# A change to a kernel

A Trainium2 kernel in Tile. Each change is traced through the code before it is run; then its result is given, and at the end why.

## The inputs

From the reference program:

~~~python
D_MODEL = 1024
BATCH = 1
SEQ = 1024
DEPTH = 1
N_MIXERS = 2
FNET_GROUPS = 8
FNET_GROUP_DIM = D_MODEL // FNET_GROUPS
DIFF_HEADS = 8
DK = D_MODEL // (2 * DIFF_HEADS)
DV = 2 * DK
QK_WIDTH = DIFF_HEADS * 2 * DK
V_WIDTH = DIFF_HEADS * DV
Q_BLOCK = 128
ALIBI_MAX_BIAS = 8.0
D_FF = 2816
CONV_WIDTH = 3
LN_EPS = 1e-5
ALPHA = (2.0 * DEPTH) ** 0.25
BETA = (8.0 * DEPTH) ** -0.25
kernel_name = "hybrid_fnet_diffattn_encoder"
_drawn_inputs = setup_inputs
def setup_inputs(seed: int = 0) -> dict:
    key = jax.random.key(seed)
    keys = iter(jax.random.split(key, 64))
    def nrm(shape, scale):
        return jax.random.normal(next(keys), shape, jnp.float32) * scale
    def gain(n):
        return 1.0 + nrm((n,), 0.02)
    d = {}
    d["x"] = nrm((BATCH, SEQ, D_MODEL), 1.0)
    d["c"] = nrm((BATCH, D_MODEL), 1.0)
    def ada(prefix):
        d[prefix + "ada_w"] = nrm((D_MODEL, 6 * D_MODEL), 0.5 * D_MODEL ** -0.5)
        d[prefix + "ada_b"] = nrm((6 * D_MODEL,), 0.01)
    def ln(name):
        d[name + "_g"] = gain(D_MODEL)
        d[name + "_b"] = nrm((D_MODEL,), 0.01)
    def ffn(prefix):
        d[prefix + "ffn_w_up"] = nrm((D_MODEL, 2 * D_FF), BETA * D_MODEL ** -0.5)
        d[prefix + "ffn_conv_w"] = nrm((CONV_WIDTH, 2 * D_FF), CONV_WIDTH ** -0.5)
        d[prefix + "ffn_conv_b"] = nrm((2 * D_FF,), 0.01)
        d[prefix + "ffn_w_down"] = nrm((D_FF, D_MODEL), BETA * D_FF ** -0.5)
    ada("l0_")
    d["l0_fnet_w_out"] = nrm((D_MODEL, D_MODEL), BETA * D_MODEL ** -0.5)
    ln("l0_ln_mix")
    ffn("l0_")
    ln("l0_ln_ffn")
    ada("l1_")
    w_qk = nrm((D_MODEL, 2 * QK_WIDTH), D_MODEL ** -0.5)
    w_v = nrm((D_MODEL, V_WIDTH), BETA * D_MODEL ** -0.5)
    d["l1_attn_w_in"] = jnp.concatenate([w_qk, w_v], axis=1)
    d["l1_attn_lambda_q1"] = nrm((DK,), 0.1)
    d["l1_attn_lambda_k1"] = nrm((DK,), 0.1)
    d["l1_attn_lambda_q2"] = nrm((DK,), 0.1)
    d["l1_attn_lambda_k2"] = nrm((DK,), 0.1)
    d["l1_attn_subln_g"] = gain(DV)
    d["l1_attn_w_out"] = nrm((V_WIDTH, D_MODEL), BETA * V_WIDTH ** -0.5)
    ln("l1_ln_mix")
    ffn("l1_")
    ln("l1_ln_ffn")
    return d
def setup_inputs(seed=0):
    import zlib
    import numpy as np
    out = dict(_drawn_inputs(seed))
    spreads = {}
    factors = {'l0_ada_b': 8.0,
     'l0_ln_mix_g': 7.338,
     'l0_ln_mix_b': 14.852,
     'l0_ffn_conv_b': 64.0,
     'l0_ln_ffn_g': 8.004,
     'l0_ln_ffn_b': 16.336,
     'l0_ffn_w_up': 3.813,
     'l0_ffn_conv_w': 3.782,
     'l0_ffn_w_down': 3.751}
    for name, (base, spread) in spreads.items():
        noise = np.random.default_rng([zlib.crc32(name.encode()), seed]).standard_normal(out[name].shape)
        drawn = base * np.exp(spread * noise) if base else spread * noise
        out[name] = __import__('jax').numpy.asarray(drawn.astype(out[name].dtype))
    for name, factor in factors.items():
        out[name] = (out[name] * factor).astype(out[name].dtype)
    return out
~~~

## The kernel

This version passes the check below.

~~~python
import math
from contextlib import ExitStack
import concourse.bass as bass
import concourse.tile as tile
from concourse import mybir
from concourse._compat import with_exitstack
F32 = mybir.dt.float32
F32R = mybir.dt.float32r
AF = mybir.ActivationFunctionType
ALU = mybir.AluOpType
MS = bass.MemoryType
S = 1024
D = 1024
F = 2816
NB = F // 128
KT = D // 128
ALPHA = 2.0 ** 0.25
EPS = 1e-5
HALF_DC = 0.5 * S / math.sqrt(S * 128.0)
IN_NAMES = (
    "x", "xm", "c", "ada_w", "ada_b", "ada_b2", "w_ab", "w_ny", "mix_g", "mix_b", "w_up", "cw",
    "w_down", "ffn_g", "ffn_b", "dft_seq", "dft_ch", "ny_ch", "ny_mask", "ident",
)
@with_exitstack
def encoder_layer(ctx: ExitStack, tc: tile.TileContext, I, out: bass.AP):
    nc = tc.nc
    act, dve, pool, pe, sp = nc.scalar, nc.vector, nc.gpsimd, nc.tensor, nc.sync
    cp = ctx.enter_context(tc.tile_pool(name="cp", bufs=1))
    sm = ctx.enter_context(tc.tile_pool(name="sm", bufs=6))
    big = ctx.enter_context(tc.tile_pool(name="big", bufs=1))
    dram = ctx.enter_context(tc.tile_pool(name="dram", bufs=1, space=MS.DRAM))
    def slot(i, shape, dt, name):
        return big.tile([128] + list(shape), dt, tag=f"s{i}", name=name)
    x1d = dram.tile([S, D], F32, name="x1d")
    gd = dram.tile([NB, 128, S], F32, name="gd")
    def split(hi, lo, src):
        act.activation(hi, src, AF.Copy)
        dve.tensor_tensor(lo, src, hi, ALU.subtract)
    mhalf = cp.tile([128, 1], F32, name="mhalf")
    pool.memset(mhalf, -0.5)
    ccol = cp.tile([128, KT], F32, name="ccol")
    sp.dma_start(ccol, I["c"])
    pairs = ((0, 4), (2, 6), (1, 5), (3, 7))
    xt = [None] * 8
    for pr in pairs:
        for t in pr[::-1]:
            xt[t] = slot(t, [D], F32, f"x{t}")
            sp.dma_start(xt[t], I["x"][128 * t : 128 * t + 128, :])
    stage_c1 = []
    for i in range(3):
        r = slot(36 + i, [2, 512], F32, f"c1raw{i}")
        sp.dma_start(r, I["dft_seq"][i])
        stage_c1.append(r)
    sel = cp.tile([128, 4, 128], F32, tag="sel", name="sel")
    pool.memset(sel, 0.0)
    for i in range(4):
        pool.memset(sel[32 * i : 32 * i + 1, i, :], 1.0)
    ca = cp.tile([128, KT], F32, name="ca")
    act.activation(ca, ccol, AF.Silu)
    cb = cp.tile([128, KT, 32], F32, name="cb")
    dve.tensor_copy(cb, ca.unsqueeze(2).broadcast_to([128, KT, 32]))
    psA = tc.tile_pool(name="psA", bufs=1, space=MS.PSUM)
    ps = psA.__enter__()
    def bank(i, name, shape=(512,)):
        return ps.tile([128] + list(shape), F32, tag=f"b{i}", name=name)
    mod_r, mod_c = {}, {}
    n_aw = [0]
    def ada_load(sec, part=0, parts=1):
        n = 1024 // parts
        abt = cp.tile([128, 256], F32, tag="abt", bufs=2, name=f"abt{sec}_{part}")
        sp.dma_start(abt[:, : n // 4], I["ada_b"][sec] if parts == 1 else I["ada_b2"][sec, part])
        ws = []
        c0 = 1024 * sec + n * part
        for i in range(KT // parts):
            w = slot((31, 32, 33, 34, 35, 47)[n_aw[0] % (6 if sec < 2 else 3)], [parts, n], F32, f"aw{sec}_{part}_{i}")
            n_aw[0] += 1
            rows = I["ada_w"][128 * parts * i : 128 * parts * (i + 1), c0 : c0 + n]
            sp.dma_start(w, rows.rearrange("(k p) n -> p k n", p=128))
            ws += [w[:, k, :] for k in range(parts)]
        return abt, ws, n // 4, f"{sec}_{part}"
    def ada_mm(sec, loaded, col=None, bk=7):
        abt, ws, q, nm = loaded
        pm = bank(bk, f"ada{nm}", (q,))
        for kt in range(KT):
            for g in range(4):
                pe.matmul(pm[32 * g : 32 * g + 32, :], cb[:, kt, :], ws[kt][:, q * g : q * g + q],
                          start=(kt == 0), stop=(kt == KT - 1), tile_position=(0, 32 * g))
        dve.tensor_tensor(abt[:, :q], pm, abt[:, :q], ALU.add)
        mod_r[sec] = abt
        if col is not None:
            nb_ = q // 128
            pt = bank(7, f"adat{nm}", (nb_, 128))
            for b in range(nb_):
                pe.transpose(pt[:, b, :], abt[:, 128 * b : 128 * b + 128], ident)
            dve.tensor_copy(col.rearrange("p (i b) -> p i b", b=nb_), pt.rearrange("p b (i r) -> p i b r", r=32)[:, :, :, 0])
    def row_bcast(sec, dst, get_bank):
        for h in range(2):
            pb = get_bank(f"bc{sec}_{h}")
            for q in range(2):
                pe.matmul(pb[:, 256 * q : 256 * q + 256], sel[:, 2 * h + q, :], mod_r[sec], start=True, stop=True)
            act.activation(dst[:, 512 * h : 512 * h + 512], pb, AF.Copy)
    SH1, SC1, G1, SH2, SC2, G2 = range(6)
    ident = cp.tile([128, 128], F32, name="ident")
    sp.dma_start(ident, I["ident"])
    sc1 = cp.tile([128, 8], F32, name="sc1")
    sc1r = cp.tile([128, 8], F32, name="sc1r")
    for part in range(2):
        cs = slice(4 * part, 4 * part + 4)
        ada_mm(SC1, ada_load(SC1, part, 2), sc1r[:, cs])
        dve.tensor_scalar(sc1[:, cs], sc1r[:, cs], 1.0, None, ALU.add)
    sh1 = cp.tile([128, 8], F32, name="sh1")
    dch = slot(45, [512], F32, "dch")
    sp.dma_start(dch, I["dft_ch"])
    nyr = slot(44, [8, 128], F32, "nyr")
    sp.dma_start(nyr, I["ny_ch"])
    nym = cp.tile([128, 8], F32, name="nym")
    sp.dma_start(nym, I["ny_mask"])
    ada_mm(SH1, ada_load(SH1), sh1)
    shpm = cp.tile([128, 8, 2], F32, name="shpm")
    for k, sgn in ((0, 1.0), (1, -1.0)):
        dve.tensor_scalar(shpm[:, :, k], sh1, sgn * HALF_DC, None, ALU.mult)
    bh = [slot(8 + 2 * t, [D], F32R, f"bh{t}") for t in range(4)]
    bl = [slot(9 + 2 * t, [D], F32R, f"bl{t}") for t in range(4)]
    eh = [[slot(16 + 4 * t + 2 * q, [D], F32R, f"eh{q}{t}") for t in range(2)] for q in range(2)]
    el = [[slot(17 + 4 * t + 2 * q, [D], F32R, f"el{q}{t}") for t in range(2)] for q in range(2)]
    n_f = [0]
    def fold_split(name, a, b, op, h, l, cs):
        v = slot(39 + n_f[0] % 5, [512], F32, f"f{name}_{cs.start}")
        n_f[0] += 1
        dve.tensor_tensor(v, a[:, cs], b[:, cs], op)
        split(h[:, cs], l[:, cs], v)
    for t, t4 in pairs:
        ve = sm.tile([128, 2], F32, tag="ve2", name=f"vea{t}")
        mu = sm.tile([128, 2], F32, tag="mu2", name=f"mua{t}")
        if t in (0, 2):
            junk = slot(46, [D], F32, f"junk{t}")
            su = sm.tile([128, 2], F32, tag="su2", name=f"sua{t}")
            act.activation(junk, xt[t4], AF.Copy, accum_out=su[:, 0:1])
            dve.tensor_scalar(mu[:, 1:2], su[:, 0:1], -1.0 / D, None, ALU.mult)
            act.activation(junk, xt[t4], AF.Square, bias=mu[:, 1:2], accum_out=su[:, 1:2])
            dve.tensor_scalar(ve[:, 1:2], su[:, 1:2], 1.0 / D, EPS, ALU.mult, ALU.add)
            todo = ((0, t),)
        else:
            todo = ((1, t4), (0, t))
        for i, tt in todo:
            st = sm.tile([128, 2, 6], F32, tag="st", name=f"sta{tt}")
            for q in range(2):
                dve.bn_stats(st[:, q, :], xt[tt][:, 512 * q : 512 * q + 512])
            mv = sm.tile([128, 2], F32, tag="mv", name=f"mva{tt}")
            dve.bn_aggr(mv, st)
            dve.tensor_scalar(ve[:, i : i + 1], mv[:, 1:2], EPS, None, ALU.add)
            dve.tensor_scalar(mu[:, i : i + 1], mv[:, 0:1], -1.0, None, ALU.mult)
        rs = sm.tile([128, 2], F32, tag="rs2", name=f"rsa{t}")
        pool.tensor_tensor(rs, ve, mhalf.broadcast_to([128, 2]), ALU.pow)
        nb = sm.tile([128, 2], F32, tag="nb2", name=f"nba{t}")
        dve.tensor_tensor(nb, mu, rs, ALU.mult)
        act.activation(xt[t4], xt[t4], AF.Identity, scale=rs[:, 1:2], bias=nb[:, 1:2])
        if t == 3:
            dve.tensor_scalar(xt[t], xt[t], rs[:, 0:1], nb[:, 0:1], ALU.mult, ALU.add)
        else:
            act.activation(xt[t], xt[t], AF.Identity, scale=rs[:, 0:1], bias=nb[:, 0:1])
    c1h, c1l = [], []
    for i in range(3):
        h = slot(25 + 2 * i, [2, 512], F32R, f"c1h{i}")
        l = slot(26 + 2 * i, [2, 512], F32R, f"c1l{i}")
        split(h, l, stage_c1[i])
        c1h.append(h)
        c1l.append(l)
    dch_hl = slot(24, [2, 512], F32R, "dch_hl")
    dch_h, dch_l = dch_hl[:, 0], dch_hl[:, 1]
    nyt = slot(48, [8, 128], F32R, "nyt")
    for c0 in (0, 512):
        cs = slice(c0, c0 + 512)
        for t, t4 in pairs:
            fold_split(f"b{t}", xt[t], xt[t4], ALU.subtract, bh[t], bl[t], cs)
        for t, t4 in pairs:
            dve.tensor_tensor(xt[t][:, cs], xt[t][:, cs], xt[t4][:, cs], ALU.add)
        for p in (0, 1):
            for q, op in ((0, ALU.add), (1, ALU.subtract)):
                fold_split(f"e{q}{p}", xt[p], xt[p + 2], op, eh[q][p], el[q][p], cs)
    split(dch_h, dch_l, dch)
    act.activation(nyt, nyr, AF.Copy)
    w_raw = {}
    w_slots = ((35, 46), (47, 6), (25, 26), (27, 28))
    e_slots = (45, 34, 30, 46)
    def w_load(gp):
        a = slot(w_slots[gp][0], [D], F32, f"wa{gp}")
        b = slot(w_slots[gp][1], [D], F32, f"wb{gp}")
        sp.dma_start(a, I["w_ab"][0, :, gp, :])
        sp.dma_start(b, I["w_ab"][1, :, gp, :])
        w_raw[gp] = (a, b)
    g1 = slot(7, [D], F32, "g1")
    ada_mm(G1, ada_load(G1))
    row_bcast(G1, g1, lambda n: bank(7, n))
    w_load(0)
    w_load(1)
    P_t, Q_t = [None] * 4, [None] * 4
    zn = cp.tile([128, 128], F32R, name="zn")
    pool.memset(zn.bitcast(F32), 0.0)
    dcs = cp.tile([128, 8, 2], F32, name="dcs")
    u5 = cp.tile([128, 2, 8], F32R, name="u5")
    pN = bank(6, "pN")
    n_o = [0]
    def hl3(ps_ap, hi_l, lo_l, hi_r, lo_r, first, last):
        pe.matmul(ps_ap, hi_l, hi_r, start=first, stop=False)
        pe.matmul(ps_ap, hi_l, lo_r, start=False, stop=False)
        pe.matmul(ps_ap, lo_l, hi_r, start=False, stop=last)
    def obank(name):
        n_o[0] += 1
        return bank(n_o[0] % 4, name)
    def mm_odd(c):
        cs = slice(128 * c, 128 * c + 128)
        po = obank(f"po{c}")
        for i, t in enumerate((0, 2, 1, 3)):
            hl3(po, bh[t][:, cs], bl[t][:, cs], c1h[t // 2][:, t % 2, :], c1l[t // 2][:, t % 2, :], i == 0, i == 3)
        return po
    def mm_even(c):
        cs = slice(128 * c, 128 * c + 128)
        pv = obank(f"pe{c}")
        for q in range(2):
            fs = slice(256 * q, 256 * q + 256)
            for t in range(2):
                hl3(pv[:, fs], eh[q][t][:, cs], el[q][t][:, cs], c1h[2][:, t, fs], c1l[2][:, t, fs], t == 0, t == 1)
        return pv
    def odd(u):
        return u.rearrange("p (h i r) -> p h i r", h=2, r=2)[:, :, :, 1]
    def even(u):
        return u.rearrange("p (h i r) -> p r h i", h=2, r=4)[:, 0:4:2]
    uv = {}
    LOOK = 1
    pos_ = {c: mm_odd(c) for c in range(LOOK)}
    for c in range(8):
        pv = mm_even(c)
        po = pos_.pop(c)
        uh = slot(2 * (c % 3), [1024], F32R, f"uh{c}")
        ul = slot(2 * (c % 3) + 1, [1024], F32R, f"ul{c}")
        po_v = po.rearrange("p (h i) -> p h i", h=2)
        pv_v = pv.rearrange("p (q h i) -> p q h i", q=2, h=2)
        sc = sc1[:, c : c + 1]
        act.activation(odd(uh), po_v, AF.Identity, scale=sc)
        dve.scalar_tensor_tensor(odd(ul), po_v, sc, odd(uh), ALU.mult, ALU.subtract)
        for q in range(2):
            act.activation(even(uh)[:, q], pv_v[:, q], AF.Identity, scale=sc)
            dve.scalar_tensor_tensor(even(ul)[:, q], pv_v[:, q], sc, even(uh)[:, q], ALU.mult, ALU.subtract)
        dve.scalar_tensor_tensor(dcs[:, c, :], pv[:, 0:256:128], sc, shpm[:, c, :], ALU.mult, ALU.add)
        dve.tensor_copy(uh[:, 0:1], dcs[:, c, 0:1])
        dve.tensor_tensor(ul[:, 0:1], dcs[:, c, 0:1], uh[:, 0:1], ALU.subtract)
        uv[c] = (uh, ul)
        if c + LOOK < 8:
            pos_[c + LOOK] = mm_odd(c + LOOK)
        for k, u in enumerate((uh, ul)):
            pe.matmul(pN, nyt[:, c, :], u[:, 0:512], start=(c == 0 and k == 0), stop=(c == 7 and k == 1))
        if c % 2 == 0:
            continue
        gp = c // 2
        pp = bank(4, f"pp{gp}")
        pq = bank(5, f"pq{gp}")
        for dst, base, rng in ((pp, 0, slice(0, 512)), (pq, 256, slice(512, 1024))):
            for e in range(2):
                uh, ul = uv[2 * gp + e]
                ls = slice(base + 128 * e, base + 128 * e + 128)
                hl3(dst, dch_h[:, ls], dch_l[:, ls], uh[:, rng], ul[:, rng], e == 0, e == 1)
        P_t[gp] = slot(36 + gp, [2, 512], F32R, f"P{gp}")
        Q_t[gp] = slot(40 + gp, [2, 512], F32R, f"Q{gp}")
        split(P_t[gp][:, 0, :], P_t[gp][:, 1, :], pp)
        pool.memset(Q_t[gp][:, :, 0:1].bitcast(F32), 0.0)
        split(Q_t[gp][:, 0, 1:512], Q_t[gp][:, 1, 1:512], pq[:, 1:512])
    w_load(2)
    w_load(3)
    alt = cp.tile([128, 128], F32R, name="alt")
    act.activation(alt, nyt[:, 0, 0:1].broadcast_to([128, 128]), AF.Copy)
    W = {}
    for gp in range(4):
        a, b = w_raw[gp]
        e = slot(e_slots[gp], [D], F32, f"we{gp}")
        pool.tensor_tensor(e, a, b, ALU.add)
        pool.tensor_tensor(a, a, b, ALU.subtract)
        for k, w in ((0, e), (1, a)):
            pool.tensor_tensor(w, w, g1, ALU.mult)
            h = slot(8 + 4 * gp + 2 * k, [D], F32R, f"wh{gp}_{k}")
            l = slot(9 + 4 * gp + 2 * k, [D], F32R, f"wl{gp}_{k}")
            split(h, l, w)
            W[gp, k] = (h, l)
    zt = slot(34, [2, 4, 128], F32R, "zt")
    pool.memset(zt.bitcast(F32), 0.0)
    split(u5[:, 0, :], u5[:, 1, :], dcs[:, :, 1])
    p5 = bank(4, "p5", (4,))
    for e in range(2):
        ls = slice(128 * e, 128 * e + 128)
        hl3(p5, dch_h[:, ls], dch_l[:, ls], u5[:, 0, e::2], u5[:, 1, e::2], e == 0, e == 1)
    split(zt[:, 0, :, 0], zt[:, 1, :, 0], p5)
    p8 = bank(5, "p8", (8,))
    for k in range(2):
        pe.matmul(p8, alt, u5[:, k, :], start=(k == 0), stop=(k == 1))
    n5 = cp.tile([128, 1], F32, name="n5")
    n5j = cp.tile([128, 8], F32, name="n5j")
    dve.scalar_tensor_tensor(n5j, p8, 1.0, nym, ALU.mult, ALU.mult, accum_out=n5)
    nyk = slot(44, [512], F32R, "nyk")
    for dst, src in ((nyk, pN), (zn[:, 0:1], n5)):
        act.activation(dst, src, AF.Copy)
        dve.tensor_tensor(dst[64:72], src[64:72], dst[64:72], ALU.subtract)
    wr = slot(6, [D], F32, "wnr")
    sp.dma_start(wr, I["w_ny"])
    dve.tensor_tensor(wr, wr, g1, ALU.mult)
    wn = slot(24, [D], F32R, "wn")
    act.activation(wn, wr, AF.Copy)
    dve.tensor_tensor(wn[32:40], wr[32:40], wn[32:40], ALU.subtract)
    sh2 = cp.tile([128, 8], F32, name="sh2")
    ada_mm(SH2, ada_load(SH2), sh2)
    sc2 = cp.tile([128, 8], F32, name="sc2")
    sc2r = cp.tile([128, 8], F32, name="sc2r")
    ada_mm(SC2, ada_load(SC2), sc2r)
    dve.tensor_scalar(sc2, sc2r, 1.0, None, ALU.add)
    mixg = slot(47, [D], F32, "mixg")
    sp.dma_start(mixg, I["mix_g"])
    mixb = slot(46, [D], F32, "mixb")
    sp.dma_start(mixb, I["mix_b"])
    h2t = [slot(k, [S], F32, f"h2t{k}") for k in range(KT)]
    def inv_std(ss, name):
        ve = sm.tile([128, 1], F32, tag="ve", name=f"ve_{name}")
        dve.tensor_scalar(ve, ss, 1.0 / D, EPS, ALU.mult, ALU.add)
        rs = sm.tile([128, 1], F32, tag="rs", name=f"rs_{name}")
        pool.tensor_tensor(rs, ve, mhalf, ALU.pow)
        return rs
    for n_t, t in enumerate((1, 2, 3, 0)):
        ts_ = slice(128 * t, 128 * t + 128)
        xr = []
        for m, src in ((0, I["x"]), (1, I["xm"])):
            v = slot(25 + (2 * n_t + m) % 3, [D], F32, f"xr{t}_{m}")
            sp.dma_start(v, src[ts_, :])
            xr.append(v)
        if n_t == 2:
            l_g2 = ada_load(G2)
        s_ = [slot(28 + (2 * n_t + m) % 3, [D], F32, f"s{t}_{m}") for m in range(2)]
        sums = [sm.tile([128, 2], F32, tag=f"sum{m}", name=f"sum{t}_{m}") for m in range(2)]
        for h in range(2):
            hs = slice(512 * h, 512 * h + 512)
            pa = bank((4 * n_t + 2 * h) % 6, f"A{t}_{h}")
            pb = bank((4 * n_t + 2 * h + 1) % 6, f"B{t}_{h}")
            for gp in range(4):
                hl3(pa, P_t[gp][:, 0, ts_], P_t[gp][:, 1, ts_], W[gp, 0][0][:, hs], W[gp, 0][1][:, hs], gp == 0, False)
            pe.matmul(pa, nyk[:, ts_], wn[:, hs], start=False, stop=True)
            for gp in range(4):
                hl3(pb, Q_t[gp][:, 0, ts_], Q_t[gp][:, 1, ts_], W[gp, 1][0][:, hs], W[gp, 1][1][:, hs],
                    gp == 0, gp == 3 and t > 0)
            if t == 0:
                for gp in range(4):
                    hl3(pb, zt[:, 0, gp, :], zt[:, 1, gp, :], W[gp, 0][0][:, hs], W[gp, 0][1][:, hs], False, False)
                pe.matmul(pb, zn, wn[:, hs], start=False, stop=True)
            for m in range(2):
                dve.scalar_tensor_tensor(xr[m][:, hs], xr[m][:, hs], ALPHA, pa, ALU.mult, ALU.add)
                dve.scalar_tensor_tensor(s_[m][:, hs], pb, (-1.0, 1.0)[m], xr[m][:, hs], ALU.mult, ALU.add,
                                         accum_out=sums[m][:, h : h + 1])
        if n_t == 3:
            ada_mm(G2, l_g2, bk=4)
        for m in range(2):
            nm = f"m{t}_{m}"
            x1 = s_[m]
            nmu = sm.tile([128, 1], F32, tag="nmu", name=f"nmu{nm}")
            dve.tensor_scalar(nmu, sums[m][:, 0:1], sums[m][:, 1:2], -1.0 / D, ALU.add, ALU.mult)
            ss = sm.tile([128, 1], F32, tag="ss", name=f"ss{nm}")
            act.activation(xr[m], x1, AF.Square, bias=nmu, accum_out=ss)
            rs = inv_std(ss, nm)
            dve.scalar_tensor_tensor(x1, x1, nmu, mixg, ALU.add, ALU.mult)
            sx = sm.tile([128, 1], F32, tag="sx", name=f"sx{nm}")
            dve.scalar_tensor_tensor(x1, x1, rs, mixb, ALU.mult, ALU.add, accum_out=sx)
            pool.dma_start(x1d[512 * m + 128 * t : 512 * m + 128 * t + 128, :], x1)
            nmu2 = sm.tile([128, 1], F32, tag="nmu2", name=f"nmv{nm}")
            dve.tensor_scalar(nmu2, sx, -1.0 / D, None, ALU.mult)
            hh = slot((35, 48)[m], [D], F32, f"h{nm}")
            ss2 = sm.tile([128, 1], F32, tag="ss2", name=f"st{nm}")
            act.activation(hh, x1, AF.Square, bias=nmu2, accum_out=ss2)
            rs2 = inv_std(ss2, "h" + nm)
            nb = sm.tile([128, 1], F32, tag="nb", name=f"nb{nm}")
            dve.tensor_tensor(nb, nmu2, rs2, ALU.mult)
            act.activation(hh, x1, AF.Identity, scale=rs2, bias=nb)
            for q in range(2):
                pt = bank(6 + q, f"tr{nm}_{q}", (4, 128))
                for b in range(4):
                    k = 4 * q + b
                    pe.transpose(pt[:, b, :], hh[:, 128 * k : 128 * k + 128], ident)
                for b in range(4):
                    k = 4 * q + b
                    if m == 0:
                        parts = [(h2t[k][:, ts_], pt[:, b, :])]
                    elif t == 0:
                        parts = [(h2t[k][:, 512:513], pt[:, b, 0:1]), (h2t[k][:, 897:1024][:, ::-1], pt[:, b, 1:128])]
                    else:
                        parts = [(h2t[k][:, 897 - 128 * t : 1025 - 128 * t][:, ::-1], pt[:, b, :])]
                    for dst, src in parts:
                        if b % 2:
                            act.activation(dst, src, AF.Identity, scale=sc2[:, k : k + 1], bias=sh2[:, k : k + 1])
                        else:
                            dve.tensor_scalar(dst, src, sc2[:, k : k + 1], sh2[:, k : k + 1], ALU.mult, ALU.add)
    T_slots = list(range(8, 24)) + list(range(36, 44)) + [24, 44, 25, 26]
    B = {(kh, ph): [h2t[4 * kh + q][:, 512 * ph : 512 * ph + 512] for q in range(4)] for kh in range(2) for ph in range(2)}
    ops = {}
    def t_op(name, n, pieces):
        hi, lo = [], []
        for i in range(2):
            h = slot(T_slots[4 * n + 2 * i], [2, 512], F32R, f"T{name}h{i}")
            l = slot(T_slots[4 * n + 2 * i + 1], [2, 512], F32R, f"T{name}l{i}")
            for q in range(2):
                split(h[:, q, :], l[:, q, :], pieces[2 * i + q])
                hi.append(h[:, q, :])
                lo.append(l[:, q, :])
        ops[name] = (hi, lo)
    def comb(name, x, y, op, sl):
        out_ = []
        for i in range(2):
            v = slot(sl + i, [2, 512], F32, f"{name}_{i}")
            for q in range(2):
                pool.tensor_tensor(v[:, q, :], x[2 * i + q], y[2 * i + q], op)
                out_.append(v[:, q, :])
        return out_
    cw = cp.tile([128, NB, 2, 4], F32, name="cw")
    sp.dma_start(cw, I["cw"])
    raws = {}
    def up_load(j):
        sl = (45, 27) if j == 0 else ((29, 30) if j % 2 else (27, 28))
        raws[j] = []
        for q in range(2):
            r = slot(sl[q], [4, 256], F32, f"wu{j}_{q}")
            sp.dma_start(r, I["w_up"][j, q])
            raws[j].append(r)
    up_load(0)
    up_load(1)
    raw0 = raws[0]
    a0 = {}
    for n, (kh, v) in enumerate(((0, 0), (0, 1), (1, 0), (1, 1))):
        o = slot(T_slots[24 + n], [2, 4, 128], F32R, f"a0_{n}")
        split(o[:, 0], o[:, 1], raw0[kh][:, :, 128 * v : 128 * v + 128])
        a0[kh, v] = o
    t_op("B11", 0, B[0, 0])
    t_op("B21", 1, B[1, 0])
    t_op("B12", 5, B[0, 1])
    t_op("B22", 2, B[1, 1])
    psA.__exit__(None, None, None)
    psb = ctx.enter_context(tc.tile_pool(name="psB", bufs=8, space=MS.PSUM))
    def gated(j, u_v, u_g):
        tv = []
        for v, u in ((0, u_v), (1, u_g)):
            tt = slot(3 + (2 * j + v) % 3, [S], F32, f"t{j}_{v}")
            w = cw[:, j, v, :]
            act.activation(tt, u, AF.Identity, scale=w[:, 1:2], bias=w[:, 3:4])
            dve.scalar_tensor_tensor(tt[:, 1:S], u[:, 0 : S - 1], w[:, 0:1], tt[:, 1:S], ALU.mult, ALU.add)
            dve.scalar_tensor_tensor(tt[:, 0 : S - 1], u[:, 1:S], w[:, 2:3], tt[:, 0 : S - 1], ALU.mult, ALU.add)
            tv.append(tt)
        act.activation(tv[1], tv[1], AF.Gelu)
        gg = u_g
        dve.tensor_tensor(gg[:, 0:513], tv[0][:, 0:513], tv[1][:, 0:513], ALU.mult)
        dve.tensor_tensor(gg[:, 513:1024][:, ::-1], tv[0][:, 513:1024], tv[1][:, 513:1024], ALU.mult)
        pool.dma_start(gd[j], gg)
    u0 = []
    acc0 = {}
    for ph in range(2):
        for v in range(2):
            acc = psb.tile([128, 512], F32, tag="x", name=f"x0_{ph}{v}")
            for kh in range(2):
                o = a0[kh, v]
                th, tl = ops[("B11", "B12", "B21", "B22")[2 * kh + ph]]
                for kt in range(4):
                    hl3(acc, o[:, 0, kt, :], o[:, 1, kt, :], th[kt], tl[kt], kh == 0 and kt == 0, kh == 1 and kt == 3)
            acc0[ph, v] = acc
    T1 = comb("T1", B[0, 1], B[0, 0], ALU.subtract, 31)
    T2 = comb("T2", B[1, 1], T1, ALU.subtract, 33)
    t_op("T2", 4, T2)
    t_op("T1", 3, T1)
    T3 = comb("T3", B[1, 1], B[0, 1], ALU.subtract, 31)
    T4 = comb("T4", T2, B[1, 0], ALU.subtract, 46)
    t_op("T3", 5, T3)
    t_op("T4", 6, T4)
    for v in range(2):
        u = slot(v, [S], F32, f"u0_{v}")
        for ph in range(2):
            act.activation(u[:, 512 * ph : 512 * ph + 512], acc0[ph, v], AF.Copy)
        u0.append(u)
    gated(0, u0[0], u0[1])
    A_slots = [33, 34, 35, 45, 46, 47, 48]
    for j in range(1, NB):
        if j > 1:
            up_load(j)
        raw = raws[j]
        A11, A21 = raw[0][:, :, 0:128], raw[0][:, :, 128:256]
        A12, A22 = raw[1][:, :, 0:128], raw[1][:, :, 128:256]
        S12 = slot(31, [2, 4, 128], F32, f"S12_{j}")
        S34 = slot(32, [2, 4, 128], F32, f"S34_{j}")
        S1, S2, S3, S4 = S12[:, 0], S12[:, 1], S34[:, 0], S34[:, 1]
        pool.tensor_tensor(S1, A21, A22, ALU.add)
        pool.tensor_tensor(S2, S1, A11, ALU.subtract)
        pool.tensor_tensor(S3, A11, A21, ALU.subtract)
        pool.tensor_tensor(S4, A12, S2, ALU.subtract)
        def product(n, a, tname):
            o = slot(A_slots[n], [2, 4, 128], F32R, f"a{j}_{n}")
            split(o[:, 0], o[:, 1], a)
            acc = psb.tile([128, 512], F32, tag="x", name=f"x{j}_{n}")
            th, tl = ops[tname]
            for kt in range(4):
                hl3(acc, o[:, 0, kt, :], o[:, 1, kt, :], th[kt], tl[kt], kt == 0, kt == 3)
            return acc
        if j == NB - 1:
            g2 = slot(27, [D], F32, "g2")
            row_bcast(G2, g2, lambda n: psb.tile([128, 512], F32, tag="x", name=n))
        p12 = slot(6, [2, 512], F32, f"p12_{j}")
        u34 = slot(7, [2, 512], F32, f"u34_{j}")
        p1, u2, u3, u4 = p12[:, 0], p12[:, 1], u34[:, 0], u34[:, 1]
        uv_ = slot((2 * j) % 3, [S], F32, f"uv{j}")
        ug_ = slot((2 * j + 1) % 3, [S], F32, f"ug{j}")
        x = product(0, A11, "B11")
        act.activation(p1, x, AF.Copy)
        x = product(1, S2, "T2")
        dve.tensor_tensor(u2, x, p1, ALU.add)
        x5 = product(2, S1, "T1")
        dve.tensor_tensor(u4, x5, u2, ALU.add)
        x = product(3, A12, "B21")
        dve.tensor_tensor(uv_[:, 0:512], x, p1, ALU.add)
        x = product(4, S3, "T3")
        dve.tensor_tensor(u3, x, u2, ALU.add)
        dve.tensor_tensor(ug_[:, 512:], x5, u3, ALU.add)
        x = product(5, S4, "B22")
        dve.tensor_tensor(uv_[:, 512:], x, u4, ALU.add)
        x = product(6, A22, "T4")
        dve.tensor_tensor(ug_[:, 0:512], u3, x, ALU.subtract)
        gated(j, uv_, ug_)
    NK = NB // 2
    PAIRS = [(k, min(2, NK - k)) for k in range(0, NK, 2)]
    NP = len(PAIRS)
    T_n = [T_slots[4 * n : 4 * n + 4] for n in range(7)]
    bq = {
        (0, 0): T_n[0] + T_n[4][:2],
        (1, 0): T_n[4][2:] + T_n[3],
        (0, 1): T_n[1] + T_n[5][:2],
        (1, 1): T_n[5][2:] + T_n[2],
    }
    Bq = {}
    n_g = [0]
    raw_g, Sg = {}, {}
    def w_load(kh, nh, i, slots=None):
        k, n = PAIRS[i]
        w = slot((slots or bq[kh, nh])[i], [n, 512], F32, f"wd{kh}{nh}_{k}{'r' if slots else ''}")
        r0 = 128 * (NK * kh + k)
        sp.dma_start(w, I["w_down"][r0 : r0 + 128 * n, 512 * nh : 512 * nh + 512].rearrange("(k p) n -> p k n", p=128))
        Bq[kh, nh, i] = w
    def g_load(mh, kh, i, dst=None):
        k, n = PAIRS[i]
        n_g[0] += dst is None
        g = dst if dst is not None else slot((33, 34, 47, 48)[n_g[0] % 4 - 1], [n, 512], F32, f"gr{n_g[0]}")
        k0 = NK * kh + k
        sp.dma_start(g, gd[k0 : k0 + n, :, 512 * mh : 512 * mh + 512].rearrange("k p c -> p k c"))
        return g
    def sub(eng, d, x, y):
        eng.tensor_tensor(d, x, y, ALU.subtract)
        return d
    def load(p, i):
        if p == 1:
            w_load(0, 0, i)
            raw_g[p, i] = g_load(0, 0, i)
        elif p == 2:
            w_load(1, 0, i)
            raw_g[p, i] = g_load(0, 1, i)
        elif p == 5:
            w_load(0, 1, i)
            Sg[i] = slot(bq[1, 0][i], [PAIRS[i][1], 512], F32, f"Sg{i}")
            g_load(1, 0, i, Sg[i])
            raw_g[p, i] = g_load(1, 1, i)
        elif p == 6:
            w_load(1, 1, i)
            raw_g[p, i] = g_load(0, 0, i)
        elif p == 7:
            raw_g[p, i] = (g_load(0, 0, i), g_load(1, 0, i, slot(bq[1, 0][i], [PAIRS[i][1], 512], F32, f"gA21_{i}")))
        elif p == 3:
            raw_g[p, i] = g_load(0, 1, i)
        else:
            w_load(1, 0, i, bq[1, 1])
            raw_g[p, i] = g_load(1, 1, i, slot(bq[1, 0][i], [PAIRS[i][1], 512], F32, f"gA22_{i}"))
    def comb(p, i):
        r = raw_g.pop((p, i))
        B = {(kh, nh): Bq.get((kh, nh, i)) for kh in range(2) for nh in range(2)}
        we = dve if i % 2 else pool
        if p == 1:
            return r, B[0, 0]
        if p == 2:
            return r, B[1, 0]
        if p == 5:
            pool.tensor_tensor(Sg[i], Sg[i], r, ALU.add)
            return Sg[i], sub(we, B[0, 1], B[0, 1], B[0, 0])
        if p == 6:
            return sub(pool, Sg[i], Sg[i], r), sub(we, B[0, 1], B[1, 1], B[0, 1])
        if p == 7:
            return sub(pool, r[0], r[0], r[1]), sub(we, B[0, 0], B[0, 1], B[0, 0])
        if p == 3:
            return sub(pool, r, r, Sg[i]), B[1, 1]
        return r, sub(pool, B[1, 0], B[0, 1], B[1, 0])
    fin = bq[0, 0] + bq[0, 1]
    def operands(p, i, ab):
        res = []
        for side in range(2):
            hs, ls = (((28, 31), (32, 35)), ((45, 46), (29, 30)))[side]
            h_s, l_s = hs[i % 2], ls[i % 2]
            if p == 4:
                if i in (0, 1, 2, 5):
                    h_s, l_s = fin[2 * (i % 5) + side], fin[6 + 2 * (i % 5) + side]
            h = slot(h_s, [PAIRS[i][1], 512], F32R, f"d{p}_{side}h{i}")
            l = slot(l_s, [PAIRS[i][1], 512], F32R, f"d{p}_{side}l{i}")
            split(h, l, ab[side])
            res += [h, l]
        return res
    L, R = slice(0, 512), slice(512, 1024)
    C = [[slot(c, [D], F32, f"C{hf}_{m}") for m, c in enumerate(sl)] for hf, sl in enumerate(((0, 1, 4, 5), (2, 6, 7, 3)))]
    xr = {}
    def x_load(half, m):
        xr[half, m] = slot((24, 44)[m % 2], [D], F32, f"xf{half}_{m}")
        r0 = 512 * half + 128 * m
        sp.dma_start(xr[half, m], x1d[r0 : r0 + 128, :])
    def store(half, m):
        r0 = 512 * half + 128 * m
        (pool, sp)[half].dma_start(out[r0 : r0 + 128, :], C[half][m])
    def evac(p, m, x):
        c0, c1 = C[0][m], C[1][m]
        nm = f"f{p}{m}"
        if p == 1:
            act.activation(c1[:, L], x, AF.Copy)
        elif p == 2:
            dve.tensor_tensor(c0[:, L], x, c1[:, L], ALU.add)
        elif p == 5:
            act.activation(c1[:, R], x, AF.Copy)
        elif p == 6:
            dve.tensor_tensor(c1[:, L], x, c1[:, L], ALU.add)
            dve.tensor_tensor(c1[:, R], c1[:, R], c1[:, L], ALU.add)
        elif p == 3:
            dve.tensor_tensor(c0[:, R], x, c1[:, R], ALU.add)
        elif p == 7:
            dve.tensor_tensor(c1[:, R], x, c1[:, R], ALU.add)
            dve.tensor_tensor(c1[:, L], x, c1[:, L], ALU.add)
        elif m < 3:
            t = slot((33, 34)[m % 2], [512], F32, f"pg{m}")
            dve.tensor_tensor(t, x, g2[:, L], ALU.mult)
            dve.scalar_tensor_tensor(c1[:, L], t, -1.0, c1[:, L], ALU.mult, ALU.add, accum_out=st1[m][:, 0:1])
            nmu = sm.tile([128, 1], F32, tag="nmu", name=f"nmu{nm}")
            dve.tensor_scalar(nmu, st1[m][:, 0:1], st1[m][:, 1:2], -1.0 / D, ALU.add, ALU.mult)
            normed(1, m, nmu)
        else:
            t = slot((33, 34)[m % 2], [512], F32, f"pg{m}")
            dve.tensor_tensor(t, x, g2[:, L], ALU.mult)
            dve.tensor_tensor(c1[:, L], c1[:, L], t, ALU.subtract)
            dve.bn_stats(st1[m][:, 0, :], c1[:, L])
            mv = sm.tile([128, 2], F32, tag="mv", name=f"mv{nm}")
            dve.bn_aggr(mv, st1[m])
            ve = sm.tile([128, 1], F32, tag="ve", name=f"ve{nm}")
            dve.tensor_scalar(ve, mv[:, 1:2], EPS, None, ALU.add)
            rs = sm.tile([128, 1], F32, tag="rs", name=f"rs{nm}")
            pool.tensor_tensor(rs, ve, mhalf, ALU.pow)
            dve.scalar_tensor_tensor(c1, c1, mv[:, 0:1], ffg, ALU.subtract, ALU.mult)
            dve.scalar_tensor_tensor(c1, c1, rs, ffb, ALU.mult, ALU.add)
            store(1, m)
    def upper(m):
        c0, nm = C[0][m], f"fu{m}"
        sx = sm.tile([128, 1], F32, tag="sx", name=f"sx{nm}")
        pool.tensor_tensor(c0, c0, g2, ALU.mult)
        dve.scalar_tensor_tensor(c0, xr[0, m], ALPHA, c0, ALU.mult, ALU.add, accum_out=sx)
        nmu = sm.tile([128, 1], F32, tag="nmu", name=f"nmu{nm}")
        dve.tensor_scalar(nmu, sx, -1.0 / D, None, ALU.mult)
        normed(0, m, nmu)
    def normed(half, m, nmu):
        c, nm = C[half][m], f"fn{half}{m}"
        ss = sm.tile([128, 1], F32, tag="ss", name=f"ss{nm}")
        junk = cp.tile([128, D], mybir.dt.bfloat16, tag="sel", name=f"junk{nm}")
        act.activation(junk, c, AF.Square, bias=nmu, accum_out=ss)
        rs = inv_std(ss, nm)
        nb = sm.tile([128, 1], F32, tag="nb", name=f"nb{nm}")
        dve.tensor_tensor(nb, nmu, rs, ALU.mult)
        act.activation(c, c, AF.Identity, scale=rs, bias=nb)
        pool.tensor_tensor(c, c, ffg, ALU.mult)
        dve.tensor_tensor(c, c, ffb, ALU.add)
        store(half, m)
    st1 = []
    def lower(m):
        c1 = C[1][m]
        pool.tensor_tensor(c1, c1, g2, ALU.mult)
        dve.scalar_tensor_tensor(c1[:, L], xr[1, m][:, L], ALPHA, c1[:, L], ALU.mult, ALU.add)
        if m < 3:
            st = sm.tile([128, 2], F32, tag="sum0", name=f"stl{m}")
            dve.scalar_tensor_tensor(c1[:, R], xr[1, m][:, R], ALPHA, c1[:, R], ALU.mult, ALU.add, accum_out=st[:, 1:2])
        else:
            st = sm.tile([128, 2, 6], F32, tag="st", name=f"stl{m}")
            dve.scalar_tensor_tensor(c1[:, R], xr[1, m][:, R], ALPHA, c1[:, R], ALU.mult, ALU.add)
            dve.bn_stats(st[:, 1, :], c1[:, R])
        st1.append(st)
    order = (1, 2, 5, 6, 3, 7, 4)
    steps = [(p, i) for p in order for i in range(NP)]
    ready, opnd, loaded, prepared, split_n = {}, {}, 0, 0, 0
    TAIL = {3: 2, 7: 2, 4: 4}
    acc, late = None, []
    XL = {(3, 3): (0, 0), (3, 4): (0, 1), (7, 2): (0, 2), (7, 3): (0, 3), (7, 4): (1, 0), (7, 5): (1, 1), (4, 1): (1, 2), (4, 2): (1, 3)}
    ctx.enter_context(tc.manual_schedule(engines={mybir.EngineType.SP}))
    for n, (p, i) in enumerate(steps):
        while loaded < min(len(steps), n + 7):
            load(*steps[loaded])
            loaded += 1
        while prepared < min(len(steps), n + 3):
            ready[steps[prepared]] = comb(*steps[prepared])
            prepared += 1
        if (p, i) in XL:
            x_load(*XL[p, i])
        if i == 0:
            acc = [psb.tile([128, 512], F32, tag="x", name=f"o{p}_{m}") for m in range(4)]
            late = []
        if (p, i) == (3, 0):
            ffg = slot(25, [D], F32, "ffg")
            sp.dma_start(ffg, I["ffn_g"])
            ffb = slot(26, [D], F32, "ffb")
            sp.dma_start(ffb, I["ffn_b"])
        if p == 4 and 1 <= i <= 4:
            lower(i - 1)
        while split_n < min(len(steps), n + 1):
            opnd[steps[split_n]] = operands(*steps[split_n], ready.pop(steps[split_n]))
            split_n += 1
        late.append((PAIRS[i], opnd.pop((p, i))))
        if p == 7 and 1 <= i <= 4:
            upper(i - 1)
        tail = TAIL.get(p, 0)
        if i < NP - max(tail, 1):
            todo, final = [late.pop()], False
        elif i == NP - 1:
            todo, final = late, True
        else:
            continue
        for m in range(4):
            ms = slice(128 * m, 128 * m + 128)
            for (k, kn), (gh, gl, wh, wl) in todo:
                for q in range(kn):
                    hl3(acc[m], gh[:, q, ms], gl[:, q, ms], wh[:, q, :], wl[:, q, :], k + q == 0, k + q == NK - 1)
            if final:
                evac(p, m, acc[m])
def _constants():
    import numpy as np
    scale = 1.0 / math.sqrt(S * 128.0)
    n = np.arange(S // 2)[:, None]
    def cs(k, f):
        return f(2.0 * np.pi * ((n * k[None, :]) % S) / S) * scale
    k1 = np.arange(1, 512, 2)
    odd = np.concatenate([cs(k1, np.cos), cs(k1, np.sin)], 1)
    k0 = np.arange(0, 512, 4)
    c0 = cs(k0, np.cos)
    alt = ((-1.0) ** n[:, 0]) * scale
    dc = 0.5 * (scale + alt)
    ny = 0.5 * (alt - scale)
    c0[:, 0] = dc
    s0 = cs(k0, np.sin)
    s0[:, 0] = ny
    k2 = np.arange(2, 512, 4)
    even = np.concatenate([c0, s0, cs(k2, np.cos), cs(k2, np.sin)], 1)[:256]
    dft_odd = odd.reshape(4, 128, 512).transpose(1, 0, 2)
    dft_even = even.reshape(2, 128, 512).transpose(1, 0, 2)
    d = np.arange(128)[:, None]
    j = np.arange(64)[None, :]
    ang = 2.0 * np.pi * ((d * j) % 128) / 128.0
    ch = np.zeros((128, 2, 2, 128))
    for e in range(2):
        ch[:, 0, e, 64 * e : 64 * e + 64] = np.cos(ang)
        ch[:, 1, e, 64 * e : 64 * e + 64] = np.sin(ang)
    nyc = np.zeros((128, 8, 128))
    for g in range(8):
        for r in (0, 32, 64):
            nyc[:, g, r + g] = (-1.0) ** np.arange(128)
    nym = np.zeros((128, 8))
    for g in range(8):
        nym[[g, 32 + g, 64 + g], g] = 1.0
    f = np.float32
    seq = np.stack([dft_odd[:, 0:2], dft_odd[:, 2:4], dft_even])
    return {
        "dft_seq": np.ascontiguousarray(seq, f),
        "dft_ch": np.ascontiguousarray(ch.reshape(128, 512), f),
        "ny_ch": np.ascontiguousarray(nyc, f),
        "ny_mask": np.ascontiguousarray(nym, f),
        "ident": np.eye(128, dtype=f),
    }
def _order():
    return list(range(513)) + list(range(1023, 512, -1))
def arrange(i):
    import numpy as np
    def rows(v):
        return np.ascontiguousarray(np.broadcast_to(v, (128, v.shape[0])))
    x = i["x"][0]
    wo = i["l0_fnet_w_out"].reshape(8, 128, D)
    wa = wo[:, 0:64]
    wb = np.zeros_like(wa)
    wb[:, 1:] = wo[:, :64:-1]
    w_ab = np.stack([w.reshape(4, 128, D).transpose(1, 0, 2) for w in (wa, wb)])
    w_ny = np.zeros((128, D), wo.dtype)
    for r in (0, 32, 64):
        w_ny[r : r + 8] = wo[:, 64]
    wu = i["l0_ffn_w_up"].reshape(2, 4, 128, 2, NB, 128)
    cw = np.concatenate([i["l0_ffn_conv_w"], i["l0_ffn_conv_b"][None]], 0).reshape(4, 2, NB, 128)
    a = {
        "x": x,
        "xm": x[_order()[512:]],
        "c": i["c"].reshape(KT, 128).T,
        "ada_w": i["l0_ada_w"],
        "ada_b": np.repeat(i["l0_ada_b"].reshape(6, 4, 256), 32, axis=1),
        "ada_b2": np.repeat(i["l0_ada_b"].reshape(6, 2, 4, 128), 32, axis=2),
        "w_ab": w_ab,
        "w_ny": w_ny,
        "mix_g": rows(i["l0_ln_mix_g"]),
        "mix_b": rows(i["l0_ln_mix_b"]),
        "w_up": wu.transpose(4, 0, 2, 1, 3, 5).reshape(NB, 2, 128, 4, 256),
        "cw": cw.transpose(3, 2, 1, 0),
        "w_down": i["l0_ffn_w_down"],
        "ffn_g": rows(i["l0_ln_ffn_g"]),
        "ffn_b": rows(i["l0_ln_ffn_b"]),
    }
    a.update(_constants())
    return {k: np.ascontiguousarray(a[k]) for k in IN_NAMES}
def kernel(**inputs):
    import numpy as _np
    import concourse.bacc as _bacc
    import concourse.tile as _tile
    from concourse.bass_utils import run_bass_kernel_spmd as _run
    arrays = arrange({k: _np.asarray(v) for k, v in inputs.items()})
    nc = _bacc.Bacc("TRN2", target_bir_lowering=False, num_devices=1)
    aps = {
        k: nc.dram_tensor(f"in_{k}_dram", a.shape, mybir.dt.from_np(a.dtype), kind="ExternalInput").ap()
        for k, a in arrays.items()
    }
    out = nc.dram_tensor("out_0_dram", (S, D), F32, kind="ExternalOutput").ap()
    with _tile.TileContext(nc, schedule_with_timeline_sim=True) as tc:
        encoder_layer(tc, aps, out)
    r = _run(nc, [{f"in_{k}_dram": a for k, a in arrays.items()}], core_ids=[0])
    return r.results[0]["out_0_dram"][_order()].reshape(1, S, D)
~~~

## The check

Each version is built for the chip and then run in the instruction-level simulator with its race detector on. The run must end, and the outputs must be finite and agree with the reference within bounds. A version can fail by a data race, a semaphore race, a deadlock, NaN or inf, wrong values, a read of memory that it has not written, or a refusal by the build. The simulator fills memory that was never written with NaN and refuses most reads of bytes that still belong to an earlier tile. Tile gives a tile its slot at its first write; tiles of one tag take their slots in the order in which the code first writes them, while other ready work may be reordered; a deadlock over slots is found when the kernel is built.

## Change 1, to the kernel above

~~~diff
--- before.py
+++ after.py
@@ -59,11 +59,14 @@
     act.activation(ca, ccol, AF.Silu)
     cb = cp.tile([128, KT, 32], F32, name="cb")
     dve.tensor_copy(cb, ca.unsqueeze(2).broadcast_to([128, KT, 32]))
-    psA = tc.tile_pool(name="psA", bufs=1, space=MS.PSUM)
-    ps = psA.__enter__()
+    ps = ctx.enter_context(tc.tile_pool(name="ps", bufs=1, space=MS.PSUM))
     def bank(i, name, shape=(512,)):
         return ps.tile([128] + list(shape), F32, tag=f"b{i}", name=name)
-    mod_r, mod_c = {}, {}
+    n_x = [0]
+    def xbank(name):
+        n_x[0] += 1
+        return bank(n_x[0] % 8, name)
+    mod_r = {}
     n_aw = [0]
     def ada_load(sec, part=0, parts=1):
         n = 1024 // parts
@@ -322,7 +325,7 @@
         rs = sm.tile([128, 1], F32, tag="rs", name=f"rs_{name}")
         pool.tensor_tensor(rs, ve, mhalf, ALU.pow)
         return rs
-    for n_t, t in enumerate((1, 2, 3, 0)):
+    for n_t, t in enumerate((1, 2, 0, 3)):
         ts_ = slice(128 * t, 128 * t + 128)
         xr = []
         for m, src in ((0, I["x"]), (1, I["xm"])):
@@ -394,12 +397,20 @@
                             dve.tensor_scalar(dst, src, sc2[:, k : k + 1], sh2[:, k : k + 1], ALU.mult, ALU.add)
     T_slots = list(range(8, 24)) + list(range(36, 44)) + [24, 44, 25, 26]
     B = {(kh, ph): [h2t[4 * kh + q][:, 512 * ph : 512 * ph + 512] for q in range(4)] for kh in range(2) for ph in range(2)}
+    GRP = (slice(0, 384), slice(642, 1024), slice(384, 642))
+    Hh = [slot(T_slots[2 * k], [S], F32R, f"Hh{k}") for k in range(KT)]
+    Hl = [slot(T_slots[2 * k + 1], [S], F32R, f"Hl{k}") for k in range(KT)]
     ops = {}
+    def quarter(kh, ph):
+        r = slice(512 * ph, 512 * ph + 512)
+        return [Hh[4 * kh + q][:, r] for q in range(4)], [Hl[4 * kh + q][:, r] for q in range(4)]
+    for kh in range(2):
+        ops[f"B{kh + 1}1"], ops[f"B{kh + 1}2"] = quarter(kh, 0), quarter(kh, 1)
     def t_op(name, n, pieces):
         hi, lo = [], []
         for i in range(2):
-            h = slot(T_slots[4 * n + 2 * i], [2, 512], F32R, f"T{name}h{i}")
-            l = slot(T_slots[4 * n + 2 * i + 1], [2, 512], F32R, f"T{name}l{i}")
+            h = slot(T_slots[16 + 4 * n + 2 * i], [2, 512], F32R, f"T{name}h{i}")
+            l = slot(T_slots[17 + 4 * n + 2 * i], [2, 512], F32R, f"T{name}l{i}")
             for q in range(2):
                 split(h[:, q, :], l[:, q, :], pieces[2 * i + q])
                 hi.append(h[:, q, :])
@@ -427,16 +438,11 @@
     up_load(1)
     raw0 = raws[0]
     a0 = {}
+    A0_slots = (24, 44, 31, 32)
     for n, (kh, v) in enumerate(((0, 0), (0, 1), (1, 0), (1, 1))):
-        o = slot(T_slots[24 + n], [2, 4, 128], F32R, f"a0_{n}")
+        o = slot(A0_slots[n], [2, 4, 128], F32R, f"a0_{n}")
         split(o[:, 0], o[:, 1], raw0[kh][:, :, 128 * v : 128 * v + 128])
         a0[kh, v] = o
-    t_op("B11", 0, B[0, 0])
-    t_op("B21", 1, B[1, 0])
-    t_op("B12", 5, B[0, 1])
-    t_op("B22", 2, B[1, 1])
-    psA.__exit__(None, None, None)
-    psb = ctx.enter_context(tc.tile_pool(name="psB", bufs=8, space=MS.PSUM))
     def gated(j, u_v, u_g):
         tv = []
         for v, u in ((0, u_v), (1, u_g)):
@@ -451,30 +457,26 @@
         dve.tensor_tensor(gg[:, 0:513], tv[0][:, 0:513], tv[1][:, 0:513], ALU.mult)
         dve.tensor_tensor(gg[:, 513:1024][:, ::-1], tv[0][:, 513:1024], tv[1][:, 513:1024], ALU.mult)
         pool.dma_start(gd[j], gg)
-    u0 = []
-    acc0 = {}
-    for ph in range(2):
+    u0 = [slot((28, 48)[v], [S], F32, f"u0_{v}") for v in range(2)]
+    for gi, g in enumerate(GRP):
+        for k in range(KT):
+            split(Hh[k][:, g], Hl[k][:, g], h2t[k][:, g])
         for v in range(2):
-            acc = psb.tile([128, 512], F32, tag="x", name=f"x0_{ph}{v}")
-            for kh in range(2):
-                o = a0[kh, v]
-                th, tl = ops[("B11", "B12", "B21", "B22")[2 * kh + ph]]
-                for kt in range(4):
-                    hl3(acc, o[:, 0, kt, :], o[:, 1, kt, :], th[kt], tl[kt], kh == 0 and kt == 0, kh == 1 and kt == 3)
-            acc0[ph, v] = acc
-    T1 = comb("T1", B[0, 1], B[0, 0], ALU.subtract, 31)
-    T2 = comb("T2", B[1, 1], T1, ALU.subtract, 33)
-    t_op("T2", 4, T2)
-    t_op("T1", 3, T1)
-    T3 = comb("T3", B[1, 1], B[0, 1], ALU.subtract, 31)
-    T4 = comb("T4", T2, B[1, 0], ALU.subtract, 46)
-    t_op("T3", 5, T3)
-    t_op("T4", 6, T4)
-    for v in range(2):
-        u = slot(v, [S], F32, f"u0_{v}")
-        for ph in range(2):
-            act.activation(u[:, 512 * ph : 512 * ph + 512], acc0[ph, v], AF.Copy)
-        u0.append(u)
+            acc = bank((4, 5, 0, 1, 2, 3)[2 * gi + v], f"x0_{gi}{v}", (g.stop - g.start,))
+            for k in range(KT):
+                o = a0[k // 4, v]
+                hl3(acc, o[:, 0, k % 4, :], o[:, 1, k % 4, :], Hh[k][:, g], Hl[k][:, g], k == 0, k == KT - 1)
+            act.activation(u0[v][:, g], acc, AF.Copy)
+    T1 = comb("T1", B[0, 1], B[0, 0], ALU.subtract, 34)
+    T2 = comb("T2", B[1, 1], T1, ALU.subtract, 46)
+    t_op("T2", 1, T2)
+    t_op("T1", 0, T1)
+    T3 = comb("T3", B[1, 1], B[0, 1], ALU.subtract, 34)
+    T4 = comb("T4", T2, B[1, 0], ALU.subtract, 31)
+    ops["T3"] = ops["B12"]
+    for q in range(4):
+        split(ops["T3"][0][q], ops["T3"][1][q], T3[q])
+    t_op("T4", 2, T4)
     gated(0, u0[0], u0[1])
     A_slots = [33, 34, 35, 45, 46, 47, 48]
     for j in range(1, NB):
@@ -493,14 +495,14 @@
         def product(n, a, tname):
             o = slot(A_slots[n], [2, 4, 128], F32R, f"a{j}_{n}")
             split(o[:, 0], o[:, 1], a)
-            acc = psb.tile([128, 512], F32, tag="x", name=f"x{j}_{n}")
+            acc = xbank(f"x{j}_{n}")
             th, tl = ops[tname]
             for kt in range(4):
                 hl3(acc, o[:, 0, kt, :], o[:, 1, kt, :], th[kt], tl[kt], kt == 0, kt == 3)
             return acc
         if j == NB - 1:
             g2 = slot(27, [D], F32, "g2")
-            row_bcast(G2, g2, lambda n: psb.tile([128, 512], F32, tag="x", name=n))
+            row_bcast(G2, g2, xbank)
         p12 = slot(6, [2, 512], F32, f"p12_{j}")
         u34 = slot(7, [2, 512], F32, f"u34_{j}")
         p1, u2, u3, u4 = p12[:, 0], p12[:, 1], u34[:, 0], u34[:, 1]
@@ -525,13 +527,8 @@
     NK = NB // 2
     PAIRS = [(k, min(2, NK - k)) for k in range(0, NK, 2)]
     NP = len(PAIRS)
-    T_n = [T_slots[4 * n : 4 * n + 4] for n in range(7)]
-    bq = {
-        (0, 0): T_n[0] + T_n[4][:2],
-        (1, 0): T_n[4][2:] + T_n[3],
-        (0, 1): T_n[1] + T_n[5][:2],
-        (1, 1): T_n[5][2:] + T_n[2],
-    }
+    by_end = T_slots[20:24] + T_slots[16:20] + T_slots[:16]
+    bq = {kn: by_end[6 * n : 6 * n + 6] for n, kn in enumerate(((0, 0), (1, 0), (0, 1), (1, 1)))}
     Bq = {}
     n_g = [0]
     raw_g, Sg = {}, {}
@@ -703,7 +700,7 @@
         if (p, i) in XL:
             x_load(*XL[p, i])
         if i == 0:
-            acc = [psb.tile([128, 512], F32, tag="x", name=f"o{p}_{m}") for m in range(4)]
+            acc = [xbank(f"o{p}_{m}") for m in range(4)]
             late = []
         if (p, i) == (3, 0):
             ffg = slot(25, [D], F32, "ffg")
~~~

### Trace

1. Hunks in order.
 - PSUM pool: `psA` becomes one `ps` entered on `ctx`; new `xbank` rotates tags `b0`..`b7`; `mod_c` is dropped.
 - Mixer token loop order goes from (1,2,3,0) to (1,2,0,3).
 - New `GRP`, `Hh`/`Hl` (slots 8..23) and `quarter` views; `t_op` now indexes `T_slots[16 + 4n ...]`.
 - `a0` moves to slots 24, 44, 31, 32; the four B splits, `psA.__exit__` and `psB` go away.
 - `u0` moves to slots 28 and 48; block 0 of the FFN runs in three column groups; the comb slots change; T3 is written over B12.
 - `product`, `row_bcast` and `acc` use `xbank`.
 - `bq` is rebuilt from `by_end`.

2. Names. `mod_c` appears only on its defining line. `psb.tile` appeared in the block-0 loop, `product`, the `row_bcast` lambda and the phase accumulators, and all four are replaced. `T_n` was read only by the old `bq`. `n_x` is a list, so the closure can update it. No dangling name remains.

3. PSUM space. The skill gives 8 banks of 2 KiB per partition. `bank` already used tags b0..b5 for the mixer, b6 for `pN` and b7 for ada, so the pool holds eight one-bank slots. `xbank` adds no tag, and `psB` no longer asks for another eight. The total is 8 banks, which fits.

4. Columns of `h2t` by token tile.
 - t=1 writes 128:256 and 769:897.
 - t=2 writes 256:384 and 641:769.
 - t=0 writes 0:128, column 512 and 897:1024.
 - t=3 writes 384:512 and 513:641.
 
 The union is 0:1024. `GRP` has widths 384, 382 and 258, which sum to 1024 with no overlap. Could group 0 or 1 read an unwritten column? 0:384 is t=0,1,2; 642:1024 is t=2,1,0; 384:642 takes column 641 from t=2, column 512 from t=0 and the rest from t=3. All four tiles are traced before `for gi, g in enumerate(GRP)`, so every read has a writer.

5. Mixer loop with the new order. `if t == 0` for `zt` and `zn` now runs at n_t=2; the stop flag `gp == 3 and t > 0` goes with t, so the chain still closes on `pe.matmul(pb, zn, ...)`. Slots and banks follow n_t, not t: at n_t=3 pa/pb are banks 0,1 then 2,3, and G2 uses bank 4, whose last mixer user was n_t=2 (banks 2,3,4,5). Row addresses of `x1d` follow t. Unchanged in meaning.

6. `Hh[k]`/`Hl[k]` slots. `T_slots[2k]` is 8,10,..,22 and `T_slots[2k+1]` is 9,..,23, the slots of `wh`/`wl`. These were last read by the n_t=3 matmuls. The `slot()` calls come early, but a tile takes its slot at its first write, which is `split(Hh[k][:, g], ...)` after the mixer. The size is 1024 four-byte elements, 4 KiB, equal to the earlier tenant.

7. `a0` slots. 24 held `wn` and 44 held `nyk`, both last read in the n_t=3 matmul; 31 and 32 held `ada_w` pieces, last read by `ada_mm(G2, l_g2, bk=4)` at n_t=3. The writes of `a0` come later. Is slot 24 or 44 wanted again too soon? T4 takes `T_slots[24:28]` = 24,44,25,26, and its first write `t_op("T4", 2, T4)` follows every block-0 matmul. Slots 25 and 26 held `xr` at n_t=3 (25+0, 25+1), also finished.

8. Block-0 matmuls, first trip. gi=0, v=0: bank 4, width 384, 24 matmuls, `k == 0` starts and `k == 7` stops; `a0[k // 4, v]` with kt `k % 4` pairs weight half kh with h2t chunk 4kh+kt, matching `B`. Middle trip: gi=1 uses banks 0 and 1 with 382 columns. Last: gi=2 uses banks 2 and 3 with 258. Each accumulator lies alone in its 2 KiB bank, so the skill's PSUM warning about one group's first matmul clearing another's bits does not bite. All widths are at most 512. Starts 642 and 384 are element-aligned, and the widths are even. Moving operands are F32R, written as F32R by `split`. The stationary and output have 128 partitions.

9. `u0`. Slot 28: `s` of n_t=3, m=0 (28 + 6%3) is stored by `pool.dma_start(x1d...)`, then comes `u0_0`, then `wu2_1`, since `up_load(2)` takes (27, 28) and is traced after `gated(0, ...)`. `up_load(1)` uses 29 and 30. Slot 48: `h` with m=1, then `u0_1`, then `a1_6`. The three `act.activation(u0[v][:, g], acc, AF.Copy)` fill 0:1024 before `gated` reads. Slot order agrees with code order, so no slot cycle forms.

10. Combs. T1 in 34,35 (after `zt` and `h`, m=0); T2 in 46,47 (after `mixb` and `mixg`); `t_op` of both; then T3 in 34,35 after T1's last read; T4 in 31,32 after `a0_2`/`a0_3` and while T2 is still live in 46,47. T3 does not touch T2. T1's split goes to 36..39 and T2's to 40..43: `P_t` and `Q_t` slots, last read in the mixer. All tenants close in code order.

11. T3 over B12. `ops["T3"] = ops["B12"]`, so the split writes `Hh[0..3][:, 512:1024]` and the same of `Hl`. Does any later product still need B12? The list is B11, T2, T1, B21, T3, B22, T4. None does. B11 is `Hh[0..3][:, 0:512]`, disjoint. The old values were read by the block-0 matmuls of groups 1 and 2, traced earlier; Tile tracks that write-after-read. T3 itself comes from `h2t`, not `Hh`, so it is not computed from overwritten data.

12. `h2t` lifetimes. `t0_0` and `t0_1` take slots 3 and 4 in `gated(0, ...)`, after T1..T4 are traced; `uv1` takes 2, `ug1` takes 0, `p12` takes 6 and `u34` takes 7, all later. Closed.

13. `xbank` rotation. The first product uses b1, then b2..b7; j=2 begins at b0. x1_0 in b1 follows `x0_11`, x1_1 in b2 follows `x0_20`. `x5` is held across two further products, well under eight allocations. G2's two broadcasts and each phase's four accumulators move the counter the same way. Four phase accumulators held together with four from the next phase fill at most eight banks; the older ones are released by `evac` in code order.

14. `bq`. `by_end` = 40..43, 36..39, 8..23, 24 distinct slots. (0,0): 40,41,42,43,36,37; (1,0): 38,39,8..11; (0,1): 12..17; (1,1): 18..23. Each list has NP=6 entries. Slots 24, 44, 25, 26 stay with `xf`, `ffg`, `ffb`. Releases in j=21 go T2, T1, then the `Hh` halves, and none needs a later SP load, so the in-order SP queue is not held by itself.

15. `fin` = `bq[0,0] + bq[0,1]`. For p=4, i=2 the side-1 low tile takes `fin[11]`, which is `bq[0,1][5]`, whose reader `comb(4, 5)` is traced one step later (prepared reaches n+2, that is (4,4)). Is that a new cycle? The subtraction is on pool and needs only `load(4, 5)` and the old weight tile, neither waiting on the split of (4,2). `load(4,5)` targets `bq[1,1][5]` and `bq[1,0][5]`, freed in earlier phases. No cycle, and the relation by logical index was there before.

16. Weighing. Values are the same products over the same columns, in regrouped widths. No unwritten read, bank overflow or slot cycle was found. The riskiest new access is T3's split into the upper halves of `Hh`/`Hl`, closed by the trailing product list that never names B12 and by the block-0 matmuls preceding it in code. Remaining risk is an unseen builder rule on the 382 or 258 widths, on which the Trainium skill does not say. The forecast is a pass.

Verdict before the run: it passes the check (chance of passing: 88 in 100).

### Result

The version passed the check.

## Why change 1 passed

A near version deadlocked:

~~~text
DeadlockException: Deadlock detected!
Tile a0_0_1882 (needed by I-1883, InstActivation from kernel.py::37) is waiting for a slot of tag 's45' of pool 'big' (bufs=1); all of that tag's slots are held by wu0_0_1874.
Tile wu3_1_2470 (needed by I-2471, InstDMACopy from kernel.py::435) is waiting for a slot of tag 's30' of pool 'big' (bufs=1); all of that tag's slots are held by wu1_1_1880.
Tile wu4_1_2616 (needed by I-2617, InstDMACopy from kernel.py::435) is waiting for a slot of tag 's28' of pool 'big' (bufs=1); all of that tag's slots are held by wu2_1_2324.
[cut]
~~~

From that version to this one:

~~~diff
--- before.py
+++ after.py
@@ -439,5 +439,5 @@
     raw0 = raws[0]
     a0 = {}
-    A0_slots = (45, 31, 32, 33)
+    A0_slots = (24, 44, 31, 32)
     for n, (kh, v) in enumerate(((0, 0), (0, 1), (1, 0), (1, 1))):
         o = slot(A0_slots[n], [2, 4, 128], F32R, f"a0_{n}")
@@ -458,5 +458,5 @@
         dve.tensor_tensor(gg[:, 513:1024][:, ::-1], tv[0][:, 513:1024], tv[1][:, 513:1024], ALU.mult)
         pool.dma_start(gd[j], gg)
-    u0 = [slot(v, [S], F32, f"u0_{v}") for v in range(2)]
+    u0 = [slot((28, 48)[v], [S], F32, f"u0_{v}") for v in range(2)]
     for gi, g in enumerate(GRP):
         for k in range(KT):
@@ -473,5 +473,5 @@
     t_op("T1", 0, T1)
     T3 = comb("T3", B[1, 1], B[0, 1], ALU.subtract, 34)
-    T4 = comb("T4", T2, B[1, 0], ALU.subtract, 32)
+    T4 = comb("T4", T2, B[1, 0], ALU.subtract, 31)
     ops["T3"] = ops["B12"]
     for q in range(4):
@@ -528,6 +528,6 @@
     PAIRS = [(k, min(2, NK - k)) for k in range(0, NK, 2)]
     NP = len(PAIRS)
-    late = T_slots[20:24] + T_slots[16:20] + T_slots[:16]
-    bq = {kn: late[6 * n : 6 * n + 6] for n, kn in enumerate(((0, 0), (1, 0), (0, 1), (1, 1)))}
+    by_end = T_slots[20:24] + T_slots[16:20] + T_slots[:16]
+    bq = {kn: by_end[6 * n : 6 * n + 6] for n, kn in enumerate(((0, 0), (1, 0), (0, 1), (1, 1)))}
     Bq = {}
     n_g = [0]
~~~

The change could most easily have broken where block 0's weight pieces get new slots. `split(o[:, 0], o[:, 1], raw0[kh]...)` reads `wu0_0` or `wu0_1`, which `sl = (45, 27) if j == 0` puts in slots 45 and 27. `A0_slots = (24, 44, 31, 32)` shares neither. The former tenants are `wn`, `nyk` and `ada_w` pieces, whose readers are all in or before the mixer loop.

The near version had `A0_slots = (45, 31, 32, 33)`. There `a0_0` must take slot 45 at its first write, but that write reads `wu0_0`, the sole holder of slot 45. The holder cannot be released before its reader, and the reader cannot start without the slot. The message names exactly this pair: `a0_0_1882` waits on `s45`, held by `wu0_0_1874`. The waits of `wu3_1_2470` and `wu4_1_2616` are likely downstream of it.

The rule is that a tile takes a slot at its first write and `big` has one per tag; it comes from the statement of the check, `bufs=1` and the message. The `u0` move from 0 and 1 avoids waiting for `h2t`'s last readers, but no cycle is visible there (not run alone). Renaming `late` is inert.

On a chip. No chip run of this version is shown, and a pass in the simulator leaves that open.

The trace in hindsight. The forecast was right. Step 7 decided it by giving each new `a0` slot a finished tenant, and step 9 did the same for `u0`. The widths 384, 382 and 258, the banks and the 24 `bq` slots recount correctly.

Step 7 left the sharpest comparison unwritten: the slots of `a0` against 45 and 27, where its own source lies. Step 16 therefore ranked T3's overwrite of B12 as the riskiest access, not the place where the near version fell.

Step 14's remark on the SP queue was asserted, not traced. Step 16's doubt about the builder and widths 382 and 258 is settled for this build by the pass, as is step 15's question about `fin[11]`.

To carry over. When a change moves a tile to another slot of a one-buffer tag, compare that slot with the slots of every operand read by the tile's first write, as well as with its earlier tenants.
